# A change to a kernel

A Trainium2 kernel in raw Bass. Each change is traced through the code before it is run; then its result is given, and at the end why.

## The inputs

From the reference program:

~~~python
D_MODEL = 1024
BATCH = 1
SEQ = 128
DEPTH = 1
DEC_BATCH = 1
DEC_SEQ = 1024
PAST_LEN = 128
GRID_W = 64
D_MIX = D_MODEL
D_POOL = D_MIX // 2
POOL_WINDOWS = (2, 4, 8, 16)
POOL_GROUP = D_POOL // len(POOL_WINDOWS)
D_SSM = D_MIX - D_POOL
SSM_P = 16
SSM_G = D_SSM // SSM_P
SSM_N = 64
D_FF = 4 * D_MODEL
EPS = 1e-6
kernel_name = "hybrid_pool_s5_dit_prefix_step"
F32 = jnp.float32
_drawn_inputs = setup_inputs
def setup_inputs(seed: int = 0) -> dict:
    key = jax.random.key(seed)
    ks = iter(jax.random.split(key, 40))
    def nrm(shape, scale):
        return jax.random.normal(next(ks), shape, F32) * scale
    n_idx = jnp.arange(SSM_N, dtype=F32)
    return {
        "x_prompt": nrm((BATCH, SEQ, D_MODEL), 1.0),
        "x_sample": nrm((DEC_BATCH, DEC_SEQ, D_MODEL), 1.0),
        "state_ssm": nrm((DEC_BATCH, DEPTH, 2, SSM_G, SSM_N, 2), 0.3),
        "c": nrm((DEC_BATCH, D_MODEL), 1.0),
        "c_ctx": nrm((D_MODEL,), 1.0),
        "norm_mix": 1.0 + nrm((DEPTH, D_MODEL), 0.02),
        "norm_mlp": 1.0 + nrm((DEPTH, D_MODEL), 0.02),
        "w_ada": nrm((DEPTH, D_MODEL, 6 * D_MODEL), 0.5 * D_MODEL ** -0.5),
        "b_ada": nrm((DEPTH, 6 * D_MODEL), 0.02),
        "w_in": nrm((DEPTH, D_MODEL, D_MIX), D_MODEL ** -0.5),
        "w_out": nrm((DEPTH, D_MIX, D_MODEL), D_MIX ** -0.5),
        "pool_w": nrm((DEPTH, len(POOL_WINDOWS), POOL_GROUP, POOL_GROUP), POOL_GROUP ** -0.5),
        "pool_scale": 1.0 + nrm((DEPTH, D_POOL), 0.1),
        "ssm_a_re": -0.5 + nrm((DEPTH, 2, SSM_G, SSM_N), 0.01),
        "ssm_a_im": math.pi * n_idx + nrm((DEPTH, 2, SSM_G, SSM_N), 0.01),
        "ssm_log_dt": jax.random.uniform(next(ks), (DEPTH, 2, SSM_G), F32,
                                         math.log(1e-3), math.log(1e-1)),
        "ssm_b_re": nrm((DEPTH, 2, SSM_G, SSM_N, SSM_P), (0.5 / SSM_P) ** 0.5),
        "ssm_b_im": nrm((DEPTH, 2, SSM_G, SSM_N, SSM_P), (0.5 / SSM_P) ** 0.5),
        "ssm_c_re": nrm((DEPTH, 2, SSM_G, SSM_P, SSM_N), (0.5 / SSM_N) ** 0.5),
        "ssm_c_im": nrm((DEPTH, 2, SSM_G, SSM_P, SSM_N), (0.5 / SSM_N) ** 0.5),
        "ssm_d": nrm((DEPTH, SSM_G, SSM_P), 1.0),
        "ssm_w_glu": nrm((DEPTH, D_SSM, D_SSM), D_SSM ** -0.5),
        "w_mlp1": nrm((DEPTH, D_MODEL, D_FF), D_MODEL ** -0.5),
        "w_mlp2": nrm((DEPTH, D_FF, D_MODEL), D_FF ** -0.5),
        "norm_out": 1.0 + nrm((D_MODEL,), 0.02),
    }
def setup_inputs(seed=0):
    import zlib
    import numpy as np
    out = dict(_drawn_inputs(seed))
    spreads = {}
    factors = {'state_ssm': 4.738,
     'norm_mix': 3.119,
     'norm_mlp': 6.582,
     'pool_scale': 2.874,
     'ssm_a_re': 4.353,
     'ssm_c_re': 5.579,
     'ssm_c_im': 5.411,
     'norm_out': 2.856}
    for name, (base, spread) in spreads.items():
        noise = np.random.default_rng([zlib.crc32(name.encode()), seed]).standard_normal(out[name].shape)
        drawn = base * np.exp(spread * noise) if base else spread * noise
        out[name] = __import__('jax').numpy.asarray(drawn.astype(out[name].dtype))
    for name, factor in factors.items():
        out[name] = (out[name] * factor).astype(out[name].dtype)
    return out
~~~

## The kernel

This version passes the check below. Parts that the changes do not touch are left out, as marked.

~~~python
import concourse.bass as bass
from concourse import mybir
F32 = mybir.dt.float32
F32R = mybir.dt.float32r
ALU = mybir.AluOpType
ACT = mybir.ActivationFunctionType
P = 128
D = 1024
KB = D // P
LAT, CTX = 1024, 128
T = LAT + CTX
TT = T // P
TG = 384
NG = T // TG
L = 8
CL, CC = LAT // L, CTX // L
CH = CL + CC
NR, NK = 16, CH // 16
KL = CL // 16
G, N, SP = 32, 64, 16
Q = 2 * G
# ... lines 22 to 32 left out
GB = G // 2
# ... lines 34 to 45 left out
KBYTE = 1024
RESERVED = 16 * KBYTE + 128
def build(nc, x_prompt, x_sample, state_ssm, vectors, w_ada, b_ada, w_in, w_out, pool_w, ssm_a_re, ssm_a_im, ssm_log_dt, ssm_b_re, ssm_b_im, ssm_c_re, ssm_c_im, ssm_d,
          ssm_w_glu, w_mlp1, w_mlp2, norm_out, inv_count, y_prompt, y_sample, new_state):
    V, S, PE, GP = nc.vector, nc.scalar, nc.tensor, nc.gpsimd
    def at(name, shape, offset, dt=F32):
        return nc.alloc_sbuf_tensor_at(name, list(shape), dt, offset=offset)
    R_X, R_W, R_RAW, R_A, R_U, R_P, R_S, R_C = (RESERVED + k * 512 for k in (0, 144, 208, 240, 304, 340, 376, 395))
    XH = at("x_hi", [P, KB, T], R_X, F32R)
    XL = at("x_lo", [P, KB, T], R_X + 36 * KBYTE, F32R)
    WH = [at(f"w_hi{i}", [P, 1024], R_W + i * 8 * KBYTE, F32R) for i in range(4)]
    WL = [at(f"w_lo{i}", [P, 1024], R_W + i * 8 * KBYTE + 4 * KBYTE, F32R) for i in range(4)]
    RAW = [at(f"raw{i}", [P, 1024], R_RAW + i * 4 * KBYTE) for i in range(4)]
# ... lines 59 to 81 left out
    PT = [tiny(f"pow_tmp{i}", [P, 4, Q]) for i in range(2)]
    assert small[0] <= R_P
    B1 = at("b_bar", [P, Q, SP], R_C)
    PR = at("pow_re", [P, L + 1, Q], R_C + 4096)
    PI = at("pow_im", [P, L + 1, Q], R_C + 6400)
    ID = at("identity", [P, P], R_C + 8704)
    AQ = at("a8_im_signed", [P, Q], R_C + 9216)
    ADA = [at(f"ada_cols{i}", [P, 2, KB], R_C + 9728 + 64 * i) for i in range(4)]
    COL = at("vector_cols", [P, 36], R_C + 9984)
    CONST = at("constants", [P, 4], R_C + 10144)
    EPSB, CSG, ONE = CONST[:, 0:1], CONST[:, 1:2], CONST[0:1, 2:4]
    STATS = at("stats", [P, 3, TT], R_C + 10176)
    STAT = [STATS[:, i, :] for i in range(3)]
    H0S = at("first_states", [P, Q], R_C + 10304)
    PROJ = [at(f"proj{i}", [P, L, CH], R_U + 9216 + i * 4608) for i in range(2)]
    WB = [at("to_state_a", [P, 2, GB, P], R_A), at("to_state_b", [P, 2, GB, P], R_W + 16 * KBYTE)]
    U = [at(f"u_chunks{i}", [P, GB, CH], R_U + i * 9216) for i in range(2)]
    H = [at("states_a", [P, G, NR, NK], R_P), at("states_b", [P, G, NR, NK], R_X + 18 * KBYTE)]
    E = [at("block_sums_a", [P, G, NK], R_S + 7680), at("block_sums_b", [P, G, NK], R_X + 72448)]
    FIN = at("ctx_final", [P, Q], R_C + 9472)
# ... lines 102 to 109 stand in the diff
    TPQ = at("fold_pq", [P, 1152], R_S)
# ... lines 111 to 118 stand in the diff
    PAD0 = at("padded", [P, FLAT], R_X + 36 * KBYTE + 8960)
    CTXB = at("ctx_sums", [P, CTX], R_X + 36 * KBYTE + 14144)
    PWS = at("pool_w_sb", [P, 4, P], R_X + 36 * KBYTE + 15872)
    INV = at("inv_count_b", [P, T], R_S + 4608)
    ACC = at("acc", [P, TT, D], R_U)
    YR = at("y_rows", [P, 4, T], R_U)
    YH = at("y_hi", [P, 4, TG], R_A, F32R)
    YL = at("y_lo", [P, 4, TG], R_A + 6 * KBYTE, F32R)
    STO = at("state_out", [Q, N, 2], R_S + 9216)
# ... lines 128 to 134 left out
    FH = at("f_hi", [P, 2, T], R_A, F32R)
    FL = at("f_lo", [P, 2, T], R_A + 9 * KBYTE, F32R)
# ... lines 137 to 143 left out
    SQ = at("square_dump", [P, D], R_S)
    XT = [at("x_again0", [P, D], R_S + 4608), at("x_again1", [P, D], R_S)]
    BANK = [nc.alloc_psum_tensor(f"bank{i}", [P, 512], F32) for i in range(8)]
    def scratch(name, shape):
        return nc.dram_tensor(name, shape, F32, kind="Internal").ap()
    UD, YD = scratch("u_rows", (512, T)), scratch("ssm_rows", (512, T))
    GD = scratch("gates", (2, 2, D))
    names = ["raw0", "raw1", "raw2", "raw3", "ada_used", "w_hi", "w_split", "mm_act", "mm_dve", "ev_act",
             "ev_dve", "vec_in", "dtab_in", "b_in", "bias0_in", "xt0", "xt1", "xt2", "xt3", "xt4", "xt5", "xt6", "xt7", "xt8", "id_ready", "id_zero", "sgn_ready",
# ... lines 153 to 159 stand in the diff
             "mix_hi", "mix_pool", "mix_ready", "acc", "f_ready", "fin_mm", "fin_ready", "fin_out", "no_in",
             "w2_gated", "gated_ctx", "y_final", "out_w", "tabs", "ada0", "sqr"]
    sem = {n: nc.alloc_semaphore(n) for n in names}
# ... lines 163 to 166 left out
    loc_in = [s.loc_in0, s.loc_in1]
# ... lines 168 to 209 left out
    def rows(buf, r0, r1, shift=0):
# ... lines 211 to 232 left out
    def in_order(ap):
        return ap.rearrange("p (k r j) -> p k r j", r=NR, j=L)
    def u_dst(b, h, j):
        return U[b][j * SP:(j + 1) * SP, 8 * h:8 * h + 8, :]
# ... lines 237 to 242 stand in the diff
        n = WB_ORDER.index(k)
        return BANK[4 + n % 4] if n < 8 else BANK[5 + (n - 8) % 3]
    @block.sync
    def _(sp):
# ... lines 247 to 258 left out
        def load(n, dst, src):
            free(n)
            sp.dma_start(dst, src).then_inc(raw_in[n % 4], 16)
# ... lines 262 to 294 left out
        def store_y(b, h):
            sp.wait_ge(s.y_ev, 2 * (8 * b + 4 * (h + 1)))
            g0 = b * GB + 8 * h
# ... lines 298 to 301 left out
        def load_y(ks, g):
            q = (s.yr0, s.yr1, s.yr2)[g]
            for k in ks:
                dst = YR[:, k, :]
# ... lines 306 to 334 left out
        def load_mlp(i, f0, col):
            n = FIRST_MLP + i
            if i < 2:
                dst, src = RAW[n % 4][:].rearrange("p (k f) -> p k f", k=4), w1_v[:, 4 * i:4 * i + 4, col]
            else:
                dst, src = RAW[n % 4][:], w_mlp2[0, f0, :]
# ... lines 341 to 359 left out
    def _(gp):
        GP.memset(ID[:], 0.0).then_inc(s.id_zero, 1)
        gp.wait_ge(s.id_zero, 1)
        GP.affine_select(out=ID[:], in_=ID[:], compare_op=ALU.not_equal, fill=1.0, base=0, pattern=[[-1, P]],
                         channel_multiplier=1).then_inc(s.id_ready, 1)
        gp.wait_ge(s.id_ready, 1)
        GP.memset(SGN[0:N, :], -1.0).then_inc(s.sgn_ready, 1)
        gp.wait_ge(s.sgn_ready, 1)
        GP.memset(SGN[N:P, :], 1.0).then_inc(s.sgn_ready, 1)
        gp.wait_ge(s.sgn_ready, 2)
        GP.memset(ONE[:], 1.0).then_inc(s.sgn_ready, 1)
# ... lines 371 to 377 left out
        def power_chain():
            done = [0]
            def next_(ins):
                done[0] += 1
                ins.then_inc(s.chain, 1)
                gp.wait_ge(s.chain, done[0])
            gp.wait_ge(s.powers, 1)
            next_(GP.tensor_scalar(AQ[0:N, :], PI[0:N, L, :], 1.0, None, ALU.mult))
            next_(GP.tensor_scalar(AQ[N:P, :], PI[N:P, L, :], -1.0, None, ALU.mult))
            sr, si = (v.rearrange("p (d b g) -> p d b g", d=2, b=2) for v in (PR[:, L, :], AQ[:]))
            for i in range(6):
# ... lines 389 to 391 left out
                next_(GP.tensor_tensor(dr, sr, sr, ALU.mult))
                next_(GP.tensor_tensor(di, si, si, ALU.mult))
                next_(GP.tensor_tensor(dr, dr, di, ALU.subtract))
# ... lines 395 to 400 stand in the diff
            for j in range(1, L, 2):
                gp.dma_start(u_dst(b, h, j), u_src(b, h, j)).then_inc(u_gp[b][h], 16)
        for h in range(2):
            load_u(0, h)
        def skip_weights():
            gp.wait_ge(s.cx_h, 1)
            gp.dma_start(DD[:].rearrange("p g c -> p (g c)"), ssm_d[0].rearrange("g p -> (g p)").partition_broadcast(SP)).then_inc(s.dd_in, 16)
            gp.wait_ge(s.dd_in, 16)
            GP.tensor_tensor(DD[:], DD[:], ID[0:SP, 0:SP].unsqueeze(1).to_broadcast([SP, G, SP]), ALU.mult).then_inc(s.dd_ready, 1)
        gp.wait_ge(s.st_mm, 16)
        for dst, first, second in ((C1, ssm_c_re, ssm_c_im), (C2, ssm_c_im, ssm_c_re)):
            gp.dma_start(dst[0:N], first[:]).then_inc(s.cs_in, 16)
            gp.dma_start(dst[N:P], second[:]).then_inc(s.cs_in, 16)
        for h in range(2):
            load_u(1, h)
        gp.wait_ge(s.in_mm, 24)
        gp.dma_start(PWS[:], pool_w[0].rearrange("i c d -> c i d")).then_inc(s.pw_in, 16)
# ... lines 418 to 423 stand in the diff
                  .then_inc(loc_in[b], 16)
        def load_counts(gi):
            if gi:
                gp.wait_ge(s.inv_read, gi)
                gp.wait_ge(s.inv_in, 16 * gi)
            gp.dma_start(INV[:], inv_count[gi].partition_broadcast(P)).then_inc(s.inv_in, 16)
        for b in range(2):
# ... lines 431 to 442 stand in the diff
            if h:
                load_counts(1)
            gp.wait_ge(s.y_ev, 2 * (8 + 4 * (h + 1)))
            g0 = GB + 8 * h
            for j in range(1, L, 2):
                gp.dma_start(yd[:, g0:g0 + 8, j * CH:(j + 1) * CH], Y[1][j * SP:(j + 1) * SP, 8 * h:8 * h + 8, :])\
# ... lines 449 to 462 left out
        for t in range(TT):
# ... lines 464 to 467 left out
            for n in range(2):
                gp.wait_ge(s.gated, 2 * t + n + 1)
                half = slice(n * 512, n * 512 + 512)
                GP.tensor_tensor(ACC[:, t, half], ACC[:, t, half], XT[t % 2][:, half], ALU.add).then_inc(s.acc, 1)
# ... lines 472 to 484 left out
    def _(act):
        act.dma_start(LDT[:], ssm_log_dt[0].rearrange("d g -> (d g)").partition_broadcast(P)).then_inc(s.dtab_in, 16)
        for half in (slice(0, N), slice(N, P)):
# ... lines 488 to 492 left out
        for dst, first, second in ((BX, ssm_b_re, ssm_b_im), (BY, ssm_b_im, ssm_b_re)):
# ... lines 494 to 518 left out
        def round_hi(t, ht, base):
            act.wait_ge(s.aff_a, 4 * (base + t + 1))
            act.wait_ge(s.aff_d, 4 * (base + t + 1))
            S.activation(XH[:, :, t * P:(t + 1) * P], ht[t % len(ht)][:], ACT.Copy).then_inc(s.h_hi, 1)
        def split_hi(w, n):
            raw_landed(act, n)
            if w < N_IN:
                if w >= 2:
                    act.wait_ge(s.in_mm, IN_END[w - 2] + 1)
                elif w == 1:
                    act.wait_ge(s.tr, 4)
# ... lines 530 to 536 stand in the diff
                act.wait_ge(s.mm_act, A_STRAIGHT)
                if w > W_OUT1:
                    act.wait_ge(s.mix_pool, 3)
                    act.wait_ge(s.map_mm, 12)
            else:
                act.wait_ge(s.mm_dve, 18)
            S.activation(w_split_bufs(w)[0][:], RAW[n % 4][:], ACT.Copy).then_inc(s.w_hi, 1)
        act.wait_ge(s.tabs, 2)
        def first_row(part, hf):
# ... lines 546 to 549 left out
            for i in range(2):
                j = 2 * hf + i
                S.activation(ROW0[hf][:, 256 * i:256 * i + 256], BANK[part][32 * j:32 * j + 2, 0:256], ACT.Copy).then_inc(s.row_ready, 1)
# ... lines 553 to 569 left out
        def turned_wb(k):
            b, d, i = k // 8, k // 4 % 2, k % 4
            act.wait_ge(s.wbt_mm, WB_ORDER.index(k) + 1)
            S.activation(WB[b][:, d, 4 * i:4 * i + 4, :].rearrange("p q c -> p (q c)"), wb_bank(k)[:], ACT.Copy)\
             .then_inc(s.wb_ready, 1)
        def project(a):
            i, g = IN_SEQ[a]
            act.wait_ge(s.in_mm, a + 1)
# ... lines 578 to 580 left out
            if i < 4:
                if i >= 2:
                    act.wait_ge(uds[i - 2], 16)
                dst = PROJ[i % 2]
                by_pos = dst[:].rearrange("p j (r k) -> p j r k", r=NR)
                if g < 2:
                    S.activation(by_pos[:, 3 * g:3 * g + 3, :, 0:KL], lat_jrk(src), ACT.Copy).then_inc(s.in_ev, 1)
                else:
                    S.activation(by_pos[:, 6:8, :, 0:KL], lat_jrk(src[:, 0:256]), ACT.Copy).then_inc(s.in_part, 1)
                    S.activation(by_pos[:, :, :, KL], src[:, 256:384].rearrange("p (j c) -> p j c", c=CC), ACT.Copy).then_inc(s.in_ev, 1)
                    act.wait_ge(s.in_ev, a + 1)
                    act.wait_ge(s.in_part, i + 1)
                    act.dma_start(UD[i * P:(i + 1) * P, :].rearrange("p (j c) -> p j c", c=CH), dst[:]).then_inc(uds[i], 16)
            else:
                dst = POOL[:, i - 4, :]
                dl = dst[:, 0:LAT].rearrange("p (k r j) -> p j r k", j=L, r=NR)
                if g < 2:
                    S.activation(dl[:, 3 * g:3 * g + 3], lat_jrk(src), ACT.Copy).then_inc(s.in_ev, 1)
                else:
                    S.activation(dl[:, 6:8], lat_jrk(src[:, 0:256]), ACT.Copy).then_inc(s.in_part, 1)
                    S.activation(dst[:, LAT:T].rearrange("p (c j) -> p j c", j=L),
                                 src[:, 256:384].rearrange("p (j c) -> p j c", c=CC), ACT.Copy).then_inc(s.in_ev, 1)
        def states_out(i):
            b, d, g0 = i // 16, i // 4 % 2, 8 * (i // 8 % 2) + 2 * (i % 4)
            act.wait_ge(s.st_mm, i + 1)
            src = BANK[4 + i % 4 if b == 0 else i % 4][:, 0:2 * CH].rearrange("p (g r k) -> p g r k", g=2, r=NR)
            q = d * GB + g0
# ... lines 608 to 613 stand in the diff
        for a in range(NG * N_IN):
            i, g = IN_SEQ[a]
            project(a)
            for k in WB_AT.get(a, ()):
# ... lines 618 to 620 left out
            if a in STATES_AT:
                for p_ in range(8 * STATES_AT.index(a), 8 * STATES_AT.index(a) + 8):
                    if p_ == 12:
                        act.wait_ge(s.wbt, 8)
# ... lines 625 to 632 stand in the diff
                act.wait_ge(s.in_part, 8)
                act.wait_ge(s.in_ev, 24)
            else:
                act.wait_ge(s.pad_read, gi)
            S.activation(pad_rows, POOL[:, gi, 0:LAT].rearrange("p (r c) -> p r c", c=GW), ACT.Copy).then_inc(s.pad_act, 1)
            S.activation(pad_ctx, POOL[:, gi, LAT:T], ACT.Copy).then_inc(s.pad_act, 1)
        n_half = [0]
        def ada_row(part, hf):
# ... lines 641 to 644 left out
            if part == 2:
                act.wait_ge(s.in_mm, 24)
            elif part == 4:
                act.wait_ge(s.cx_h, 1)
            if n:
                act.wait_ge(s.gates_w if n in (1, 2, 7) else s.cols2, {1: 16, 2: 32, 7: 48}.get(n, n - 2))
            for i in range(2):
                S.activation(row[:, 256 * i:256 * i + 256], BANK[4 + part % 2][64 * hf + 32 * i:64 * hf + 32 * i + 2, 0:256], ACT.Copy)\
                 .then_inc(s.row2, 1)
            if part in (2, 5):
                act.wait_ge(s.row2, 2 * (n + 1))
                act.dma_start(GD[0 if part == 2 else 1, :, hf * 512:hf * 512 + 512], row).then_inc(s.gates_w, 16)
        def ada_col(part, hf):
            act.wait_ge(s.cols2, 2 * (part - 3) + hf + 1)
            cols = BANK[4 + part % 2][:, 256 + 8 * hf:264 + 8 * hf].rearrange("p (k a) -> p a k", a=2)
            S.activation(ADA[3 if part == 3 else 2][:, :, 4 * hf:4 * hf + 4], cols, ACT.Copy).then_inc(s.acts, 1)
# ... lines 661 to 668 stand in the diff
            act.wait_ge(s.y_mm, 8 * b + i + 1)
            src = BANK[i % 4][:, 0:2 * CH].rearrange("p (g r k) -> p g r k", g=2, r=NR)
            S.activation(Y[b][:, 2 * i:2 * i + 2, 0:CL].rearrange("p g (r k) -> p g r k", r=NR), src[:, :, :, 0:KL], ACT.Gelu_apprx_tanh)\
             .then_inc(s.y_ev, 1)
            S.activation(Y[b][:, 2 * i:2 * i + 2, CL:CH], src[:, :, :, KL], ACT.Gelu_apprx_tanh).then_inc(s.y_ev, 1)
        def map_bank(i):
            return BANK[(4, 5, 7)[i % 3]]
        def map_out(i):
            act.wait_ge(s.map_mm, NG * (i // NG + 1))
            gi, ((cols, ks), has_ctx) = i // NG, map_parts(i)
            by = COL[:, 32 + gi:33 + gi]
            S.activation(by_block(POOL[:, gi, :], ks), in_order(map_bank(i)[:, cols]), ACT.Copy, scale=by).then_inc(s.map_ev, 1)
# ... lines 681 to 683 left out
        def mix_hi(gi):
            act.wait_ge(s.pooled, 4)
            act.wait_ge(s.map_ev, map_evs(8))
            S.activation(XH[:, gi, :], POOL[:, gi, :], ACT.Copy).then_inc(s.mix_hi, 1)
        def map_hi(g):
            act.wait_ge(s.map_mm, 10 + g)
            (cols, ks), has_ctx = map_parts(g)
            S.activation(by_block(XH[:, 3, :], ks), in_order(map_bank(9 + g)[:, cols]), ACT.Copy, scale=COL[:, 35:36]).then_inc(s.mix_hi, 1)
# ... lines 692 to 711 left out
        y_out(0, 2)
        ada_col(4, 1)
        for i in range(3, 8):
# ... lines 715 to 731 stand in the diff
        act.wait_ge(yd_w[1], 16 * L // 2)
        act.wait_ge(yd_g[0], 16 * L // 2)
        yds = YD.rearrange("(k p) (j c) -> p k j c", p=P, c=CH)
        dst = YR[:, 2, :]
        for g in range(2):
            act.dma_start(lat_j3(dst[:, g * TG:(g + 1) * TG]), yds[:, 2, 3 * g:3 * g + 3, 0:CL]).then_inc(yk_in[g], 16)
        act.dma_start(lat_j3(dst[:, 2 * TG:LAT]), yds[:, 2, 6:8, 0:CL]).then_inc(yk_in[2], 16)
        act.dma_start(dst[:, LAT:T].rearrange("p (j c) -> p j c", c=CC), yds[:, 2, :, CL:CH]).then_inc(yk_in[2], 16)
        y_hi(slice(0, 2), lambda g: act.wait_ge((s.yr0, s.yr1, s.yr2)[g], 16 * (4 if g == 2 else 2)))
# ... lines 741 to 743 left out
        y_hi(slice(2, 3), lambda g: act.wait_ge(yk_in[g], 16 * (2 if g == 2 else 1)))
        y_hi(slice(3, 4), lambda g: act.wait_ge((s.yr0, s.yr1, s.yr2)[g], 16 * (6 if g == 2 else 3)))
# ... lines 746 to 757 left out
        for o_ in range(18):
            act.wait_ge(s.mm_dve, o_ + 1)
            S.activation(ACC[:, o_ // 2, (o_ % 2) * 512:(o_ % 2) * 512 + 512], BANK[o_ % 4][:], ACT.Copy).then_inc(s.part_ev, 1)
# ... lines 761 to 835 left out
    def _(dve):
# ... lines 837 to 841 left out
        tt, ts, stt = V.tensor_tensor, V.tensor_scalar, V.scalar_tensor_tensor
# ... lines 843 to 876 left out
        def to_state(n, tmp, ops=(0, 1, 2)):
            b, d, h = TABLES[n]
            gs = slice(b * GB + 8 * h, b * GB + 8 * h + 8)
            q0 = d * G + gs.start
# ... lines 881 to 895 left out
        def from_state(b, d, h):
            q0 = d * G + b * GB + 8 * h
# ... lines 898 to 936 left out
        for n in (1, 2, 4):
# ... lines 938 to 945 left out
            ins = tt(PI[:, hi, :], PI[:, hi, :], PT[1][:, 0:n, :], ALU.add)
# ... lines 947 to 980 left out
        def fold(b, level, q0, nq, src, dst):
            nr, nk = src.shape[2], src.shape[3]
            n = nq * nr * nk
            p_, q_ = (t_[:, 0:n].rearrange("p (q r k) -> p q r k", q=nq, r=nr) for t_ in (TP, TQ))
            if level == 0:
                o = q0 // GB * G + b * GB + q0 % GB
                ar, ai = PR[:, L, o:o + nq], AQ[:, o:o + nq]
            else:
                ar, ai = (t_[level - 1][:, b * G + q0:b * G + q0 + nq] for t_ in (AR_, AI_))
            ar, ai = (v.unsqueeze(2).unsqueeze(3).to_broadcast([P, nq, nr, nk]) for v in (ar, ai))
            tt(q_[0:N], src[N:P], ai[N:P], ALU.mult).then_inc(s.dve, 1)
            tt(q_[N:P], src[0:N], ai[0:N], ALU.mult).then_inc(s.dve, 1)
            tt(p_, src, ar, ALU.mult).then_inc(s.dve, 1)
            count[0] += 3
            dve.wait_ge(s.dve, count[0])
            tt(dst, dst, p_, ALU.add).then_inc(s.dve, 1)
            count[0] += 1
            dve.wait_ge(s.dve, count[0])
            return tt(dst, dst, q_, ALU.add)
        def scan(b, between):
            hb = H[b]
            step = [0]
            def up(level, q0, nq, src, dst):
                then(fold(b, level, q0, nq, hb[:, q0:q0 + nq, src, :], hb[:, q0:q0 + nq, dst, :]))
                between(step[0])
                step[0] += 1
            def edge(level, q0, nq, r):
                then(fold(b, level, q0, nq, hb[:, q0:q0 + nq, r:r + 1, :], E[b][:, q0:q0 + nq, :].unsqueeze(2)))
                between(step[0])
                step[0] += 1
            def across(level, d, src, dst):
                z = hb[:, d * GB:(d + 1) * GB, 0:1, :]
# ... lines 1013 to 1023 stand in the diff
            up(2, 0, G, slice(4, 5, 1), slice(8, 9, 1))
            edge(2, 0, G, 12)
            edge(3, 0, G, 8)
            ctx_end = E[b][:, :, KL:NK].rearrange("p (d g) k -> p d (g k)", d=2)
            then(V.tensor_copy(FIN[:].rearrange("p (d g) -> p d g", d=2)[:, :, b * GB:(b + 1) * GB], ctx_end))
            then(V.memset(hb[:, :, 0, KL:NK], 0.0))
            dve.wait_ge(s.st_in, 16)
            for d in range(2):
# ... lines 1032 to 1034 left out
                ins = V.tensor_copy(z[:, :, 1:KL], e[:, :, 0:KL - 1]) if d == 0 else V.tensor_copy(z[:, :, 0:KL - 1], e[:, :, 1:KL])
                if d == 0:
                    then(ins)
                else:
                    ins.then_inc(s.cx_h, 1)
                    dve.wait_ge(s.cx_h, b + 1)
            for i in range(3):
                w = 1 << i
                across(4 + i, 0, slice(0, KL - w), slice(w, KL))
                across(4 + i, 1, slice(w, KL), slice(0, KL - w))
# ... lines 1045 to 1059 stand in the diff
            if gi == 0:
                dve.wait_ge(s.rz_zero, 1)
                dve.wait_ge(s.y_mm, 8)
                dve.wait_ge(s.acts, 2)
            src = PAD0
            for st in range(gi + 1):
                back, ahead = halves(st)
                ext = w // 2 - (1 << st)
                if st < gi:
                    lo, hi = 8 - ext, FLAT_CTX + CTX + ext
                    ins = tt(PB[st % 2][:, lo:hi], src[:, lo - back:hi - back], src[:, lo + ahead:hi + ahead], ALU.add)
                else:
# ... lines 1072 to 1075 left out
                    ins = tt(CTXB[:], src[:, lo - back:hi - back], src[:, lo + ahead:hi + ahead], ALU.add)
                if st == 0:
                    ins.then_inc(s.pad_read, 1)
# ... lines 1079 to 1083 left out
            for st in range(gi + 1):
                back, ahead = halves(st)
                ext = w // 2 - (1 << st)
                dst = PB[st % 2]
# ... lines 1088 to 1093 left out
            tt(rows(src, 0, ROWS), rows(src, 0, ROWS), INV[:, 0:LAT].rearrange("p (r c) -> p r c", c=GW), ALU.mult).then_inc(s.inv_read, 1)
            dve.wait_ge(s.inv_read, gi + 1)
            then(tt(POOL[:, gi, LAT:T], CTXB[:], POOL[:, gi, LAT:T], ALU.subtract))
            tt(lat_in, rows(src, 0, ROWS), lat_in, ALU.subtract).then_inc(s.pooled, 1)
            dve.wait_ge(s.pooled, gi + 1)
        def gate_out(i):
# ... lines 1100 to 1102 left out
            tt(a, a, BANK[(18 + i) % 4][:], ALU.add).then_inc(s.ev_dve, 1)
# ... lines 1104 to 1118 left out
                w = 4 + SPLIT_AT.index(k)
                split_lo(w, FIRST_IN + w)
        dve.wait_ge(s.chain, 32)
# ... lines 1122 to 1136 stand in the diff
            for g in range(NG):
                dve.wait_ge(s.y_split_hi, NG * n + g + 1)
                hi, lo = (v[:, ks] for v in y_split(g))
                tt(lo, YR[:, ks, g * TG:(g + 1) * TG], hi.bitcast(F32), ALU.subtract).then_inc(s.y_split, 1)
        y_lo(0, slice(0, 2))
        pool_window(1)
        y_lo(1, slice(2, 3))
        y_lo(2, slice(3, 4))
# ... lines 1145 to 1169 left out
        for g in range(NG):
            (cols, ks), has_ctx = map_parts(g)
            bank = BANK[(4, 5, 7)[g]]
# ... lines 1173 to 1270 left out
    def _(pe):
        mm = PE.matmul
# ... lines 1273 to 1277 left out
        def ada_unit(part, k):
# ... lines 1279 to 1281 left out
            for j in range(4):
                last = mm(BANK[part][32 * j:32 * j + 2, 0:256], cv, RAW[n % 4][:, 256 * j:256 * j + 256], start=(k == 0), stop=False,
                          skip_group_check=True)
            last.then_inc(s.ada_used, 1)
        def first_turn(n):
            pe.wait_ge(s.row_ready, 2 * (n + 1))
            for i in range(4):
                last = PE.transpose(BANK[6 + n // 2][:, 64 + 8 * n + 2 * i:66 + 8 * n + 2 * i], ROW0[n % 2][:, i * P:(i + 1) * P], ID[0:2, 0:2])
            last.then_inc(s.ada_cols, 1)
        pe.wait_ge(s.silu_done, 1)
        for part in range(2):
# ... lines 1293 to 1300 left out
            for j in range(4):
                last = mm(BANK[part][32 * j:32 * j + 2, 0:256], ONE[:], BIAS0[:, part * D + 256 * j:part * D + 256 * j + 256],
# ... lines 1303 to 1306 left out
        def turn_tile(t, src, base):
# ... lines 1308 to 1311 left out
            for k in range(KB):
                last = PE.transpose(turn_banks(t)[k // 4][:, (k % 4) * P:(k % 4 + 1) * P], src[:, k * P:(k + 1) * P], ID[:])
            last.then_inc(s.tr, 1)
        def project(a, k0, k1):
# ... lines 1316 to 1327 left out
            for k in range(k0, k1):
                last = three(BANK[a % 4][:, 0:TG], (wh[:, k], wl[:, k]),
                             (XH[:, k, g * TG:(g + 1) * TG], XL[:, k, g * TG:(g + 1) * TG]), k == 0, k == KB - 1)
            if k1 == KB:
                last.then_inc(s.in_mm, 1)
# ... lines 1333 to 1338 left out
        def turn_wb(k):
            b, d, i = k // 8, k // 4 % 2, k % 4
            n = WB_ORDER.index(k)
            pe.wait_ge(s.wbt, TABLES.index((b, d, i // 2)) + 1)
# ... lines 1343 to 1345 left out
            if 4 <= n < 8:
                pe.wait_ge(s.wb_ready, n - 3)
            elif 8 <= n < 11:
                pe.wait_ge(s.st_act, 16)
            elif n >= 11:
                pe.wait_ge(s.wb_ready, n - 2)
            for q in range(4):
                last = PE.transpose(wb_bank(k)[:, q * P:(q + 1) * P], WB[b][:, d, 4 * i + q, :], ID[:])
            last.then_inc(s.wbt_mm, 1)
        def states(i):
            b, d, g0 = i // 16, i // 4 % 2, 8 * (i // 8 % 2) + 2 * (i % 4)
            if i % 16 == 0:
                pe.wait_ge(s.wb_ready, 8 * (b + 1))
            if i % 8 == 0:
                pe.wait_ge(u_in[b][i // 8 % 2], 16 * L // 2)
                pe.wait_ge(u_gp[b][i // 8 % 2], 16 * L // 2)
            if i == 16:
                pe.wait_ge(s.in_ev, 24)
            if 4 <= i < 16 or i >= 20:
# ... lines 1365 to 1372 stand in the diff
            raw_landed(pe, n)
            if k == 0:
                if part == 2:
                    pe.wait_ge(s.st_act, 16)
                elif part == 4:
                    pe.wait_ge(s.gates_w, 16 * 2)
                elif part == 5:
                    pe.wait_ge(s.acts, 2)
            cv = COL[:, 0:16].rearrange("p (a k) -> p a k", a=2)[:, :, k % KB]
            for j in range(4):
                o = BANK[4 + part % 2][32 * j:32 * j + 2, 0:256]
                if k < KB:
                    last = mm(o, cv, RAW[n % 4][:, 256 * j:256 * j + 256], start=(k == 0), stop=False, skip_group_check=True)
                else:
                    last = mm(o, ONE[:], RAW[n % 4][0:1, 256 * j:256 * j + 256], start=False, stop=True, skip_group_check=True)
            last.then_inc(s.ada_used, 1)
        for a in range(2, NG * N_IN):
            project(a, 0, KB)
            for k in WB_AT.get(a, ()):
                turn_wb(k)
            if a in STATES_AT:
                for p_ in range(8 * STATES_AT.index(a), 8 * STATES_AT.index(a) + 8):
# ... lines 1395 to 1402 stand in the diff
                o = 256 + 8 * hf + 2 * i
                r0 = 0 if part < 4 else 32
                last = PE.transpose(BANK[4 + part % 2][:, o:o + 2], ROW2[0 if part < 4 else 1][:, i * P:(i + 1) * P],
                                    ID[r0:r0 + 2, r0:r0 + 2])
            last.then_inc(s.cols2, 1)
        def kernel_quad(b, u):
            h, n = u // 2, u % 2
            if u == 0:
                pe.wait_ge(s.ca_ready, 4 * (b + 1))
                if b == 0:
                    pe.wait_ge(s.dd_ready, 1)
                    pe.wait_ge(s.c_ready, 2)
            if b and n == 0:
                pe.wait_ge(s.kk_ready, 4 * (h + 1))
# ... lines 1417 to 1425 left out
            for jj, gl, g in quad:
                mm(out(jj, 128, 240), B1[:, g, :], CA[b][:, 0, gl, 0:112], start=False, stop=True, skip_group_check=True)
            if n == 1:
                for jj in range(4):
                    o = BANK[6 + h][32 * jj:32 * jj + SP, 0:480].rearrange("p (n f) -> p n f", n=2)[:, :, 112:128]
                    g = b * GB + 8 * h + jj
                    last = mm(o, ID[0:SP, 0:SP], DD[:, g:g + 5:4, :], start=False, stop=True, skip_group_check=True)
                last.then_inc(s.kk_mm, 1)
# ... lines 1434 to 1444 stand in the diff
                mm(o, LOC[b][:, g, :], U[b][:, g, :], start=True, stop=False, skip_group_check=True)
                mm(o, CA[b][:, 0, g, :], H[b][:, g, :, :], start=False, stop=False, skip_group_check=True)
                last = mm(o, CA[b][:, 1, g, :], H[b][:, GB + g, NR - 1::-1, :], start=False, stop=True,
                          skip_group_check=True)
            last.then_inc(s.y_mm, 1)
        def channel_map(i):
            gi, g = i // NG, i % NG
            if i < 3:
                pe.wait_ge(s.acts, 4)
                pe.wait_ge(s.row2, 16)
                pe.wait_ge(s.kk_ready, 16)
            elif i < 6:
                pe.wait_ge(s.ev_act, 8)
            else:
                pe.wait_ge(s.map_ev, map_evs(i - 3))
# ... lines 1460 to 1467 stand in the diff
            ada_unit2(13 + i)
            if i >= 6:
                ada_turn(3, i - 6)
        for i in range(8):
            if i % 2 == 0:
                kernel_quad(1, i // 2)
            if i < 6:
                ada_unit2(21 + i)
        for i in range(8):
            y_pair(0, i)
            ada_unit2(27 + i)
# ... lines 1479 to 1486 stand in the diff
        pe.wait_ge(s.pw_in, 16)
        for i in range(3):
            channel_map(i)
        def out_block(o_, w0):
# ... lines 1491 to 1497 left out
            for r in range(N_HALF):
                k, (wh, wl) = (4 if o_ < 18 else 0) + r, w_split_bufs(w0 + r)
                last = three(BANK[o_ % 4][:], (XH[:, k, t * P:(t + 1) * P], XL[:, k, t * P:(t + 1) * P]),
                             (wh[:, n * 512:n * 512 + 512], wl[:, n * 512:n * 512 + 512]), r == 0, r == N_HALF - 1)
            last.then_inc(s.mm_dve, 1)
        pe.wait_ge(s.w_split, W_GLU + N_GLU)
        def glu_part(g, ks, n_split):
            pe.wait_ge(s.y_split, n_split)
            yh, yl = y_split(g)
            for m in range(4):
# ... lines 1508 to 1512 left out
                for k in ks:
                    wh, wl = (v[:].rearrange("p (k f) -> p k f", k=2)[:, k % 2, m * P:(m + 1) * P] for v in w_split_bufs(W_GLU + k // 2))
                    last = three(glu_bank(g, m)[:, 0:TG], (wh, wl), (yh[:, k], yl[:, k]), k == 0, k == 3)
                if ks[-1] == 3:
                    last.then_inc(s.mm_act, 1)
# ... lines 1518 to 1522 left out
        def hidden(ch, outs):
            for i in outs:
# ... lines 1525 to 1530 left out
                for k in range(KB):
                    wh, wl = (v[:].rearrange("p (k f) -> p k f", k=4)[:, k % 4, m * P:(m + 1) * P] for v in w_split_bufs(W1 + k // 4))
                    last = three(BANK[i % 4][:, 0:TG], (wh, wl), (XH[:, k, g * TG:(g + 1) * TG], XL[:, k, g * TG:(g + 1) * TG]),
                                 k == 0, k == KB - 1)
                last.then_inc(s.mm_act, 1)
        def back(ch):
            pe.wait_ge(s.w_split, ch * 4 + (W1 + 4))
            for i in range(18):
# ... lines 1539 to 1544 left out
                for r in range(2):
                    wh, wl = w_split_bufs(W1 + 2 + r)
                    last = three(BANK[(6 + i) % 4][:], (FH[:, r, t * P:(t + 1) * P], FL[:, r, t * P:(t + 1) * P]),
                                 (wh[:, n * 512:n * 512 + 512], wl[:, n * 512:n * 512 + 512]), r == 0, r == 1)
                last.then_inc(s.mm_dve, 1)
        def back_final():
            ch = NFC - 1
            pe.wait_ge(s.w_split, ch * 4 + (W1 + 4))
            for i in range(18):
# ... lines 1554 to 1561 left out
                for r in range(2):
                    wh, wl = w_split_bufs(W1 + (2 if t < L else 0) + r)
                    last = three(BANK[(6 + i) % 4][:], (FH[:, r, t * P:(t + 1) * P], FL[:, r, t * P:(t + 1) * P]),
# ... lines 1565 to 1609 left out
def _lay_out(given):
# ... lines 1611 to 1619 left out
    rows = [given[n].reshape(-1, P) for n in ("c", "c_ctx", "norm_mix", "norm_mlp", "pool_scale")]
# ... lines 1621 to 1649 left out
~~~

## The check

Each version is built for the chip and then run in the instruction-level simulator with its race detector on. The run must end, and the outputs must be finite and agree with the reference within bounds. A version can fail by a data race, a semaphore race, a deadlock, NaN or inf, wrong values, a read of memory that it has not written, or a refusal by the build. The simulator fills memory that was never written with NaN and refuses most reads of bytes that still belong to an earlier tile.

## Change 1, to the kernel above

~~~diff
--- before.py
+++ after.py
@@ -102,8 +102,8 @@
     CA = [at("from_state_a", [P, 2, GB, P], R_X), at("from_state_b", [P, 2, GB, P], R_W)]
     LOC = [at("local_a", [P, GB, P], R_X + 36 * KBYTE), at("local_b", [P, GB, P], R_X + 54 * KBYTE)]
     KKA = at("kernels_a", [SP, GB, 15, SP], R_W + 16 * KBYTE)
-    KK = [[KKA[:, 0:8], KKA[:, 8:16]],
-          [at(f"kernels_b{h}", [SP, 8, 15, SP], o)[:] for h, o in enumerate((R_X + 62 * KBYTE, R_X + 44 * KBYTE))]]
+    KKB = at("kernels_b", [SP, GB, 15, SP], R_W + 16 * KBYTE)
+    KK = [[t_[:, 0:8], t_[:, 8:16]] for t_ in (KKA, KKB)]
     Y = [at(f"y_chunks{i}", [P, GB, CH], R_U + i * 9216) for i in range(2)]
     C1 = at("c_signed", [P, Q, SP], R_A + 6 * KBYTE)
     C2 = at("c_turned", [P, Q, SP], R_A + 10 * KBYTE)
@@ -111,8 +111,11 @@
     TP, TQ = at("fold_p", [P, 576], R_S), at("fold_q", [P, 576], R_S + 2304)
     AR_, AI_ = ([at(f"a{8 << i}_{n}", [P, Q], R_S + 4608 + 512 * (i - 1) + 256 * k) for i in range(1, 7)]
                 for k, n in enumerate(("re", "im_signed")))
-    DD = at("d_diag", [SP, G, SP], R_S + 7680)
-    ROW2 = [at("ada_row2_0", [2, 512], R_X + 16 * KBYTE)[0:2, :], at("ada_row2_1", [34, 512], R_S + 7680)[32:34, :]]
+    DD = at("d_diag", [SP, G, SP], R_A)
+    ROW2 = [at("ada_row2_0", [2, 512], R_X + 16 * KBYTE)[0:2, :], at("ada_row2_1", [34, 512], R_A + 2048)[32:34, :]]
+    COEF = at("turn_coef", [P, 2, Q], R_S + 8832)
+    ID2 = at("half_identity", [P, N], R_S + 9344)
+    ROT = [[at(f"turn_{n}{d}", [P, GB, P], R_X + (o + 18 * d) * KBYTE) for d in range(2)] for n, o in (("a", 36), ("b", 44))]
     POOL = at("pool_in", [P, 4, T], R_A + 14336)
     PB = [at(f"sums{i}", [P, PADDED], R_X + 8960 * i) for i in range(2)]
     RZ = at("column_sums", [P, PADDED], R_X + 36 * KBYTE)
@@ -153,7 +156,7 @@
              "dve", "powers", "chain", "silu_done", "ada_mm", "row_ready", "ada_cols",
              "tab_dt", "tab_e", "tab_th", "tab_sin", "sq", "root", "xn", "tr", "aff_d", "aff_a", "h_hi", "h_lo",
              "st_in", "in_mm", "in_ev", "in_part", "ud_w0", "ud_w1", "ud_w2", "ud_w3", "u_in0", "u_in1", "u_in2", "u_in3", "u_gp0", "u_gp1", "u_gp2", "u_gp3",
-             "wbt", "wbt_mm", "wb_ready", "st_mm", "st_part", "st_act", "st_dve", "cs_in", "c_ready", "dd_in", "dd_ready",
+             "wbt", "wbt_mm", "wb_ready", "st_mm", "st_part", "st_act", "st_even", "pair_mm", "rot", "rows", "down_mm", "st_dve", "cs_in", "c_ready", "dd_in", "dd_ready",
              "pad_zero", "rz_zero", "pad_act", "pad_read", "inv_in", "inv_read", "pooled", "pw_in", "map_mm", "map_ev",
              "ca_ready", "kk_mm", "kk_ready", "loc_in0", "loc_in1", "filled", "cx_h", "y_mm", "y_ev", "yd_w0", "yd_w1", "yd_w2", "yd_g0", "yd_g1", "yk0", "yk1", "yk2", "yr0", "yr1", "yr2",
              "row2", "cols2", "gates_w", "acts", "part_ev", "gated", "xt_in0", "xt_in1", "xc_in", "root_inv", "gb_in", "y_split_hi", "y_split", "so", "so_hi",
@@ -237,6 +240,8 @@
     def u_src(b, h, j):
         i = 2 * b + h
         return UD[i * P:(i + 1) * P, j * CH:(j + 1) * CH].rearrange("(g p) t -> p g t", p=SP)
+    def down_bank(b, u):
+        return BANK[u % 4] if b == 0 else BANK[6 + u % 2]
     def glu_bank(g, m):
         return BANK[4 * (g % 2) + m]
     def wb_bank(k):
@@ -395,6 +400,11 @@
                 next_(GP.tensor_tensor(di, sr, si, ALU.mult))
                 next_(GP.tensor_scalar(di, di, 2.0, None, ALU.mult))
                 sr, si = AR_[i][:], AI_[i][:]
+            for p0, own, other in ((0, 0, 1), (N, 1, 0)):
+                half = slice(p0, p0 + N)
+                next_(GP.tensor_scalar(COEF[half, own, :], PR[half, L, :], 1.0, None, ALU.mult))
+                next_(GP.tensor_scalar(COEF[half, other, :], AQ[half, :], 1.0, None, ALU.mult))
+                next_(GP.tensor_scalar(ID2[half, :], ID[half, half], 1.0, None, ALU.mult))
         power_chain()
         def load_u(b, h):
             gp.wait_ge(uds[2 * b + h], 16)
@@ -418,6 +428,7 @@
         skip_weights()
         def turn_local(b, h):
             gp.wait_ge(s.kk_ready, 8 * b + 4 * (h + 1))
+            gp.wait_ge(s.down_mm, 8)
             kv = KK[b][h].rearrange("p g e c -> p g (e c)")
             for j in range(L):
                 gp.dma_start(LOC[b][j * SP:(j + 1) * SP, 8 * h:8 * h + 8, :], kv[:, :, (L - 1 - j) * SP:(L - 1 - j) * SP + P])\
@@ -431,12 +442,12 @@
             for h in range(2):
                 turn_local(b, h)
         gp.wait_ge(s.loc_in1, 16 * 2 * L)
+        gp.wait_ge(s.down_mm, 16)
         GP.memset(PAD0[:], 0.0).then_inc(s.pad_zero, 1)
         gp.wait_ge(s.y_mm, 8)
         GP.memset(RZ[:], 0.0).then_inc(s.rz_zero, 1)
-        gp.wait_ge(s.filled, 5)
+        gp.wait_ge(s.filled, 9)
         gp.wait_ge(s.kk_ready, 16)
-        gp.wait_ge(s.gates_w, 16 * 4)
         load_counts(0)
         yd = YD.rearrange("(g p) t -> p g t", p=SP)
         for h in range(2):
@@ -530,7 +541,7 @@
             elif w < W_OUT2:
                 act.wait_ge(s.y_mm, 8)
             elif w < W_OUT2 + 2:
-                act.wait_ge(s.loc_in0, 16 * 2 * L)
+                act.wait_ge(s.loc_in1, 16 * 2 * L)
             elif w < W_OUT1:
                 act.wait_ge(s.y_mm, 16)
             elif w < W1:
@@ -608,6 +619,20 @@
             body, edge = (src[:, :, 0:NR - 1, :], src[:, :, NR - 1, :]) if d == 0 else (src[:, :, NR - 1:0:-1, :], src[:, :, 0, :])
             S.activation(H[b][:, q:q + 2, 1:NR, :], body, ACT.Copy).then_inc(s.st_part, 1)
             S.activation(E[b][:, q:q + 2, :], edge, ACT.Copy).then_inc(s.st_act, 1)
+        def even_out(i):
+            d, g0 = i // 4 % 2, 8 * (i // 8 % 2) + 2 * (i % 4)
+            act.wait_ge(s.st_mm, i + 1)
+            src = BANK[i % 4][:, 0:2 * CH].rearrange("p (g r k) -> p g r k", g=2, r=NR)
+            q = d * GB + g0
+            S.activation(H[1][:, q:q + 2, 1:NR:2, :], src[:, :, 0:NR:2, :] if d == 0 else src[:, :, NR - 1::-2, :], ACT.Copy).then_inc(s.st_even, 1)
+        def odd_out(i):
+            d, g0 = i // 4 % 2, 8 * (i // 8 % 2) + 2 * (i % 4)
+            act.wait_ge(s.pair_mm, i - 15)
+            src = BANK[i % 4][:, 0:2 * CH].rearrange("p (g r k) -> p g r k", g=2, r=NR)
+            q = d * GB + g0
+            body, edge = (src[:, :, 1:NR - 1:2, :], src[:, :, NR - 1, :]) if d == 0 else (src[:, :, NR - 2:0:-2, :], src[:, :, 0, :])
+            S.activation(H[1][:, q:q + 2, 2:NR:2, :], body, ACT.Copy).then_inc(s.st_part, 1)
+            S.activation(E[1][:, q:q + 2, :], edge, ACT.Copy).then_inc(s.st_act, 1)
         def sign_c(t, by):
             act.wait_ge(s.cs_in, 64)
             S.activation(t[:], t[:], ACT.Copy, scale=by).then_inc(s.c_ready, 1)
@@ -625,8 +650,11 @@
                     states_out(p_)
             if a in C_AT:
                 sign_c(*((C1, CSG[:]), (C2, -1.0))[C_AT.index(a)])
-        for p_ in range(16, 32):
-            states_out(p_)
+        for p_ in range(16, 34):
+            if p_ < 32:
+                even_out(p_)
+            if p_ >= 18:
+                odd_out(p_ - 2)
         def pad(gi):
             if gi == 0:
                 act.wait_ge(s.pad_zero, 1)
@@ -661,8 +689,8 @@
         def kernels_out(b, i):
             h, jj = i // 4, i % 4
             act.wait_ge(s.kk_mm, 2 * b + h + 1)
-            if b == 1 and jj == 0:
-                act.wait_ge(s.in_mm, 24)
+            if b == 1:
+                act.wait_ge(s.loc_in0, 16 * 2 * L)
             S.activation(KK[b][h][:, jj:8:4].rearrange("p n e c -> p n (e c)"),
                          BANK[6 + h][32 * jj:32 * jj + SP, 0:480].rearrange("p (n f) -> p n f", n=2), ACT.Copy).then_inc(s.kk_ready, 1)
         def y_out(b, i):
@@ -715,17 +743,19 @@
             y_out(0, i)
         for hf in range(2):
             ada_row(5, hf)
-        pad(0)
         for w in range(N_GLU):
             split_hi(W_GLU + w, FIRST_GLU + w)
         for w in range(2):
             split_hi(W_OUT2 + w, FIRST_OUT2 + w)
         for i in range(8):
             y_out(1, i)
+            if i == 1:
+                pad(0)
         def y_hi(ks, landed):
             act.wait_ge(s.cx_h, 2)
             act.wait_ge(s.y_mm, 16)
             act.wait_ge(s.loc_in1, 16 * 2 * L)
+            act.wait_ge(s.gates_w, 16 * 4)
             for g in range(NG):
                 landed(g)
                 S.activation(y_split(g)[0][:, ks], YR[:, ks, g * TG:(g + 1) * TG], ACT.Copy).then_inc(s.y_split_hi, 1)
@@ -1013,11 +1043,14 @@
                 then(fold(b, level, d * GB, GB, z[:, :, :, src], z[:, :, :, dst]))
                 between(step[0])
                 step[0] += 1
-            for n, q0 in enumerate((0, GB, 8, GB + 8)):
-                dve.wait_ge(s.st_act, 16 * b + 4 * (n + 1))
-                up(0, q0, 8, slice(1, 14, 2), slice(2, 15, 2))
-            for d in range(2):
-                edge(0, d * GB, GB, 15)
+            if b == 0:
+                for n, q0 in enumerate((0, GB, 8, GB + 8)):
+                    dve.wait_ge(s.st_act, 4 * (n + 1))
+                    up(0, q0, 8, slice(1, 14, 2), slice(2, 15, 2))
+                for d in range(2):
+                    edge(0, d * GB, GB, 15)
+            else:
+                dve.wait_ge(s.st_act, 32)
             for d in range(2):
                 up(1, d * GB, GB, slice(2, 11, 4), slice(4, 13, 4))
             edge(1, 0, G, 14)
@@ -1045,15 +1078,21 @@
             up(3, 0, G, slice(0, 1, 1), slice(8, 9, 1))
             up(2, 0, G, slice(0, 9, 8), slice(4, 13, 8))
             for d in range(2):
-                up(1, d * GB, GB, slice(0, 13, 4), slice(2, 15, 4))
-            for h in range(2):
-                for d in range(2):
-                    q0 = d * GB + 8 * h
-                    ins = fold(b, 0, q0, 8, hb[:, q0:q0 + 8, 0:15:2, :], hb[:, q0:q0 + 8, 1:16:2, :])
-                    ins.then_inc(s.filled, 1)
-                    dve.wait_ge(s.filled, 4 * b + 2 * h + d + 1)
-                    between(step[0])
-                    step[0] += 1
+                q0 = d * GB
+                ins = fold(b, 1, q0, GB, hb[:, q0:q0 + GB, 0:13:4, :], hb[:, q0:q0 + GB, 2:15:4, :])
+                ins.then_inc(s.rows, 1)
+                dve.wait_ge(s.rows, 2 * b + d + 1)
+        def turn(b, h, d):
+            q0 = d * G + b * GB + 8 * h
+            shape = [P, 8, 2, N]
+            by = COEF[:, :, q0:q0 + 8].rearrange("k a q -> k q a").unsqueeze(3).to_broadcast(shape)
+            ones = ID2[:].unsqueeze(1).unsqueeze(2).to_broadcast(shape)
+            tt(ROT[b][d][:, 8 * h:8 * h + 8, :].rearrange("k q (a n) -> k q a n", a=2), ones, by, ALU.mult).then_inc(s.rot, 1)
+        def add_down(b, u):
+            q0 = u // 2 % 2 * GB + 8 * (u // 4) + 4 * (u % 2)
+            dve.wait_ge(s.down_mm, 8 * b + u + 1)
+            dst = H[b][:, q0:q0 + 4, 1:NR:2, :]
+            tt(dst, dst, down_bank(b, u)[:, 0:2 * CH].rearrange("p (q r k) -> p q r k", q=4, k=NK), ALU.add).then_inc(s.filled, 1)
         def pool_window(gi):
             w = 2 << gi
             dve.wait_ge(s.pad_act, 2 * (gi + 1))
@@ -1122,15 +1161,25 @@
         scan(0, beside_first)
         dve.wait_ge(s.c_ready, 2)
         dve.wait_ge(s.in_mm, 24)
+        dve.wait_ge(s.chain, 38)
+        for b in (1, 0):
+            for h in range(2):
+                for d in range(2):
+                    turn(b, h, d)
         for b in range(2):
             for d in range(2):
                 for h in range(2):
                     from_state(b, d, h)
+                    k = 4 * b + 2 * d + h
+                    if k in (3, 4):
+                        for u in range(4 * (k - 3), 4 * (k - 2)):
+                            add_down(0, u)
         scan(1, lambda k: None)
+        for u in range(8):
+            add_down(1, u)
         for w in range(N_GLU):
             split_lo(W_GLU + w, FIRST_GLU + w)
         pool_window(0)
-        dve.wait_ge(s.gates_w, 16 * 4)
         dve.wait_ge(s.fin_mm, 1)
         V.tensor_copy(STO[:], BANK[6][0:Q, 0:P].rearrange("q (r n) -> q n r", r=2)).then_inc(s.fin_ready, 1)
         def y_lo(n, ks):
@@ -1365,8 +1414,32 @@
                 pe.wait_ge(s.st_act, i - 3)
             bank = BANK[4 + i % 4 if b == 0 else i % 4]
             for n in range(2):
-                last = mm(bank[:, n * CH:(n + 1) * CH], WB[b][:, d, g0 + n, :], U[b][:, g0 + n, :], start=True, stop=True)
+                last = mm(bank[:, n * CH:(n + 1) * CH], WB[b][:, d, g0 + n, :], U[b][:, g0 + n, :], start=(n == 0 or b == 0), stop=(b == 0),
+                          skip_group_check=True)
             last.then_inc(s.st_mm, 1)
+        def pair_sums(i):
+            d, g0 = i // 4 % 2, 8 * (i // 8 % 2) + 2 * (i % 4)
+            pe.wait_ge(s.rot, i % 16 // 4 + 1)
+            pe.wait_ge(s.st_even, i - 15)
+            out = BANK[i % 4][:, 0:2 * CH].rearrange("p (g r k) -> p g r k", g=2, r=NR)
+            for n in range(2):
+                src = H[1][:, d * GB + g0 + n, :, :]
+                o, src = (out[:, n, 1:NR:2, :], src[:, 1:NR:2, :]) if d == 0 else (out[:, n, 0:NR:2, :], src[:, NR - 1::-2, :])
+                last = mm(o, ROT[1][d][:, g0 + n, :], src, start=False, stop=True, skip_group_check=True)
+            last.then_inc(s.pair_mm, 1)
+        def down(b, u):
+            d, g0 = u // 2 % 2, 8 * (u // 4) + 4 * (u % 2)
+            if b == 0:
+                pe.wait_ge(s.rot, 4 + u // 2 + 1)
+            pe.wait_ge(s.rows, 2 * b + d + 1)
+            if b == 0:
+                pe.wait_ge(*((s.st_act, 32) if u < 4 else (s.filled, u - 3)))
+            else:
+                pe.wait_ge(*((s.kk_ready, 16) if u < 2 else (s.filled, 8 + u - 1)))
+            for n in range(4):
+                last = mm(down_bank(b, u)[:, n * NK * 8:(n + 1) * NK * 8], ROT[b][d][:, g0 + n, :],
+                          H[b][:, d * GB + g0 + n, 0:NR:2, :], start=True, stop=True)
+            last.then_inc(s.down_mm, 1)
         def ada_unit2(u):
             part, k = 2 + u // (KB + 1), u % (KB + 1)
             n = FIRST_ADA2 + u
@@ -1395,8 +1468,17 @@
                     states(p_)
             if a in ADA_AT:
                 ada_unit2(ADA_AT[a])
-        for p_ in range(16, 32):
-            states(p_)
+        for p_ in range(16, 34):
+            if p_ < 32:
+                states(p_)
+            if p_ >= 18:
+                pair_sums(p_ - 2)
+            if p_ in (17, 20, 23, 26, 29):
+                ada_unit2(6 + (p_ - 17) // 3)
+        for u in range(8):
+            down(0, u)
+            if u in (2, 5):
+                ada_unit2(11 + u // 3)
         def ada_turn(part, hf):
             pe.wait_ge(s.row2, 4 * (part - 2) + 2 * (hf + 1))
             for i in range(4):
@@ -1434,11 +1516,9 @@
         def y_pair(b, i):
             if i == 0:
                 pe.wait_ge(loc_in[b], 16 * 2 * L)
-            pe.wait_ge(s.filled, 4 * b + 2 * (i // 4) + 2)
+            pe.wait_ge(s.filled, 8 if b == 0 else 12 + 4 * (i // 4))
             if b or i >= 4:
                 pe.wait_ge(s.y_ev, 2 * (8 * b + i - 3))
-            else:
-                pe.wait_ge(s.st_act, 32)
             for n in range(2):
                 g = 2 * i + n
                 o = BANK[i % 4][:, n * CH:(n + 1) * CH]
@@ -1460,8 +1540,6 @@
             pe.wait_ge(s.pooled, gi + 1)
             out = BANK[(4, 5, 7)[i % 3]]
             mm(out[:, 0:TG], PWS[:, gi, :], POOL[:, gi, g * TG:(g + 1) * TG], start=True, stop=True).then_inc(s.map_mm, 1)
-        for u in range(6, 13):
-            ada_unit2(u)
         for i in range(8):
             if i % 2 == 0:
                 kernel_quad(0, i // 2)
@@ -1479,8 +1557,13 @@
             if i in (0, 2):
                 ada_turn(4, i // 2)
         ada_unit2(35)
+        for u in range(6):
+            down(1, u)
         for i in range(8):
             y_pair(1, i)
+            if i == 0:
+                for u in range(6, 8):
+                    down(1, u)
         pe.wait_ge(s.cx_h, 2)
         pe.wait_ge(s.kk_ready, 16)
         PE.transpose(BANK[6][0:Q, 0:P], FIN[:], ID[:]).then_inc(s.fin_mm, 1)
~~~

### Trace

1. Hunks in order.
- Layout: `kernels_b` moves to R_W+16K, the address of `KKA`. `DD` goes to R_A and `ROW2[1]` to R_A+2048. `COEF` and `ID2` are new in R_S. `ROT` is four [P,16,128] tensors at R_X+36K, 54K, 44K and 62K.
- Semaphores `st_even`, `pair_mm`, `rot`, `rows`, `down_mm` are added, with `down_bank` (banks 0-3, or 6-7).
- GpSimd: six more chain operations; `turn_local` waits `down_mm` 8; the `PAD0` memset waits `down_mm` 16; `load_counts` waits `filled` 9.
- Activation: the second half of the states is split into `even_out` and `odd_out`; `kernels_out` waits `loc_in0`; `pad(0)` moves later; `y_hi` waits `gates_w`.
- Vector: level 0 of scan(1) and the final level-0 fill are dropped; `turn` and `add_down` are added.
- Tensor: `pair_sums` and `down` are added, the ada units are interleaved, and the `y_pair` waits change.

2. Kernel buffers. `KKA` and `KKB` are 16*15*16*4 = 15360 bytes each on the same bytes. Does `kernels_out(1,…)` overwrite kernels of b=0 still being copied? It waits `loc_in0` at 16*2*8 = 256, and `turn_local(0,0)` and `(0,1)` issue 16 DMAs of 16 each, which is 256, the full count. The Trainium skill's DMA page says only the full increment means all data has landed. This closes for both halves. The W_OUT2 split that overwrites this area now waits `loc_in1` 256, which fits.

3. R_S in bytes. `AR_`/`AI_` end at 4608+512*5+512 = 7680. `E[0]` takes 7680 to 8832, `COEF` 8832 to 9344, `ID2` 9344 to 9600, and R_C starts at 19*512 = 9728. It fits. `INV` (4608 to 9216) and `STO` (9216 to 9728) come over COEF and ID2 later. `load_counts(0)` waits `filled` 9, which Vector issues after every `turn`, so the COEF reads are over. `STO` is written by Vector itself after `fin_mm` 1.

4. Chain count. 2 + 6*5 = 32 is the old wait; two passes of three add 6, so `dve.wait_ge(s.chain, 38)` is exact. `ID2` on partitions 64-127 takes columns 64-127 of `ID`, the identity again. COEF has PR as own and AQ as other; all 128 partitions are written for both indices.

5. `DD` at R_A, 2048 bytes on 16 partitions, overlies `WB[0]`. GpSimd loads it after `cx_h` 1, which follows scan(0)'s `st_act` 16, hence all readers of WB[0]. `ROW2[1]` spans 2048 to 4096 of R_A, below `C1` at 6K. `YH` overwrites it only after `gates_w` 64 in `y_hi`. Closed.

6. ROT in bytes relative to R_X. Each tensor is 16*128*4 = 8192 bytes.
- turn_a0: 36864 to 45056
- turn_b0: 45056 to 53248
- turn_a1: 55296 to 63488
- turn_b1: 63488 to 71680

`H[1]` ends at 36864 and `E[1]` starts at 72448: clear. `LOC[0]` and `LOC[1]` coincide with turn_a0 and turn_a1; `turn_local` waits `down_mm` 8, so `down(0,…)` has read them. `PAD0` starts at 36864+8960 = 45824, inside turn_b0, and its memset waits `down_mm` 16. Closed.

7. What else lies in 45056 to 53248? `PWS = at("pool_w_sb", [P, 4, P], R_X + 36 * KBYTE + 15872)` starts at 36864+15872 = 52736 and takes 2048 bytes, to 54784. turn_b0 runs to 53248. The overlap is 52736 to 53248: 512 bytes on all partitions, which is `ROT[1][0][:, 15, :]` and `PWS[:, 0, :]`. The removed kernels_b1 at 44K took 8*15*16*4 = 7680 bytes and ended at exactly 52736, so it did not touch PWS.

8. Is there an order between the two writers? GpSimd: `gp.wait_ge(s.in_mm, 24)` then `gp.dma_start(PWS[:], …).then_inc(s.pw_in, 16)`. It stands before `skip_weights()` and no hunk moves it. Vector: waits `c_ready` 2, `in_mm` 24, `chain` 38, then `turn(1,1,0)` writes groups 8-15 of ROT[1][0]. `chain` 38 is signalled before the PWS DMA is issued, and `in_mm` 24 is Tensor's; neither tells Vector that the DMA has landed. `pw_in` is awaited in the printed lines only by Tensor, after all `down` and `y_pair` calls. In the other direction, the printed waits of GpSimd before the DMA (`st_mm` 16, the u loads, `in_mm` 24) come from nothing behind `turn`. The two writes are unordered.

9. The reads. `pair_sums(26+…)`: i=27 gives d=0, g0 = 8+2*3 = 14, and n=1 reads group 15. It waits `rot` and `st_even`, neither of which covers the PWS DMA, so the read can race with the DMA's write too. `down(1,5)` has d=0, g0=12 and reads group 15 again. Later `channel_map(0)` reads `PWS[:, 0, :]`. If the DMA lands last, the rotation block is the pool weights; if `turn` is last, the pool weights of window 0 are gone. No schedule serves both, since every read needs its own content and PWS is loaded once.

10. Does a deadlock come first? Tensor at p_=18 does states(18), then pair_sums(16) needs `rot` 1 and `st_even` 1; Activation has issued even_out(16). states(20) needs `st_act` 17, given by odd_out(16) at Activation's p_=18, which needs `pair_mm` 1: already issued. `rot` 1 needs scan(0), whose `st_act` 16 is earlier. down(0,0) waits `st_act` 32, and down(0,4) waits `filled` 1 from add_down(0,0), issued after k=3. down(1,0) waits `kk_ready` 16, which needs `loc_in0`, which needs `down_mm` 8: earlier in Tensor's order. y_pair(1,0) waits `filled` 12, and down(1,6) waits `filled` 13 = add_down(1,4). No cycle in the printed lines. The raw-weight queue behind the earlier ada units is partly left out.

11. Banks and legality. For b=1, states uses start on n=0 only; n=1 writes other columns whose bits that start cleared, and pair_sums accumulates onto set bits, as the PSUM page of the Trainium skill describes. `down` writes 4*72 = 288 columns, within a bank. Bank 6 for `fin_mm` is reused after `filled` 16 through y_pair(1,4). `add_down` has one PSUM input. `turn` uses three free dimensions, like `fold`. Nothing here points to a refusal.

12. Weighing. The 512-byte overlap of `ROT[1][0]` with `PWS` is certain from printed offsets, and its two writers, DMA and Vector, are unordered. The race detector should meet it at turn(1,1,0) or at pair_sums(27), before any output can be compared. On a chip, wrong values would be the likely consequence. Forecast: a data race.

Verdict before the run: it fails with a data race (chance of passing: 3 in 100).

### Result

The version failed with a data race.

~~~text
RaceCondition: Single-core race (core 0)
WRITE(turn_b0_165) without proper synchronization with prior op WRITE(pool_w_sb_173) that updates pw_in to 16, but this WRITE only waited on pw_in >= 0. The prior op is SDMA packets on SWDGE queue 0 (qPoolDynamic) engines 0,1,2,3,4,5,6,7,8,9,10,11,12,13,14,15 (#29 on engine 0).
Prior Instruction I-629 :  PL DMACopy wait:S[in_mm]>=24 out=[dt.float32@pool_w_sb_173_set:[[512, 128], [128, 4], [1, 128]]] in=[dt.float32@in_pool_w_set:[[128, 128], [16384, 4], [1, 128]]] queue=qPoolDynamic mode=Copy oob_is_err=True cce_op=AluOpType.bypass single_packet=False ant_dge_precooked=False  update:S[pw_in]+=16
Current Instruction I-2398 : DVE TensorTensor out=[dt.float32@turn_b0_165_set+1024:[[2048, 128], [1, 1024]]] in=[dt.float32@half_identity_162_set:[[64, 128], [0, 8], [0, 2], [1, 64]], dt.float32@turn_coef_161_set+24:[[128, 128], [1, 8], [64, 2], [0, 64]]] op=AluOpType.mult  update:S[rot]++1
~~~

## Trying a fix

Steps 7 and 8 found it: the prior write I-629 is GpSimd's load of `pool_w_sb`, and I-2398 (`turn_b0` at +1024) is turn(1,1,0). Issuing the load after `down_mm` 16 orders it behind every write and read of the block.

~~~diff
--- before.py
+++ after.py
@@ -425,5 +425,4 @@
             load_u(1, h)
         gp.wait_ge(s.in_mm, 24)
-        gp.dma_start(PWS[:], pool_w[0].rearrange("i c d -> c i d")).then_inc(s.pw_in, 16)
         skip_weights()
         def turn_local(b, h):
@@ -445,4 +444,5 @@
         gp.wait_ge(s.down_mm, 16)
         GP.memset(PAD0[:], 0.0).then_inc(s.pad_zero, 1)
+        gp.dma_start(PWS[:], pool_w[0].rearrange("i c d -> c i d")).then_inc(s.pw_in, 16)
         gp.wait_ge(s.y_mm, 8)
         GP.memset(RZ[:], 0.0).then_inc(s.rz_zero, 1)
~~~

`down_mm` 16 follows `pair_sums` and all of `down` on Tensor, and through `rot` also every `turn`, so the load meets a dead block. Tensor awaits `pw_in` only after the last `y_pair`, so no printed cycle arises. No buffer moves and no count changes. The remaining risk is a second fault that the early race hid, in left-out lines or in the new schedule of buffers; a pass is more likely than not. Chance of passing: 72 in 100.

The patched version passed the check.

The run confirms that the later load removes the race and that no second fault fails this check; the patched version was not run on a chip. The patch cures the fault in time and gives up the load's early issue. `down_mm` 14 would cover the last read of group 15. By printed offsets, `PWS` would also fit at 53248 to 55296, before turn_a1, keeping the early load; no run tested that, and left-out lines may place other buffers there.

## Why change 1 failed

Two writes to the same bytes need an order, and so does a read against either of them. This comes from the code and the message. Before the change no wait between kernels_b1 and `PWS` was needed: the first stopped exactly where the second began. A chip is harmed: with an early landing, `turn` overwrites the window 0 weights that `channel_map` later reads (not run).

The trace in hindsight. Steps 7 and 8 decided it: the 512-byte overlap and the missing order between the writers.

Step 9's "No schedule serves both" is false of the waits alone. The failing version's printed waits also allow the DMA to land after `down(1,5)` has read group 15 and before Tensor's wait on `pw_in`; then both contents serve their readers. The patched version enforces that order. By the waits alone, wrong values were not certain on every schedule. The DMA page of the Trainium skill adds an order that step 9 does not use: all 16 engines post a completion increment for a Pool-queue DMA, each landing after that engine's earlier writes. The `DD` load is issued after the `PWS` load, and `kernel_quad(0, 0)`, which precedes `down(1,5)` on Tensor, needs `dd_in` 16 through `dd_ready`; a chip that keeps this order excludes the late landing.

Its pass settles, for the simulator, the doubts about deadlock, banks and operands in steps 10 and 11. Step 2's remark on the W_OUT2 buffers and step 10's on the ada units rested partly on left-out lines.

To carry over. When a buffer is placed at a fixed address, add up its end in bytes against every neighbour, early-issued DMA destinations included, and find what orders each pair of accesses to shared bytes of which at least one is a write.
